# Weight-stream caching and DMA issue times reworked, FFN2 norm hoisted into the preceding FFN1, X loads and output stores split per chunk, start-up DMAs gated

A Trainium2 kernel in raw Bass for eight cores, reviewed for correctness before it was run.

## The reference

~~~python
import math
import jax, jax.numpy as jnp
from jax import lax
import numpy as np
D_MODEL = 1024
BATCH = 2
SEQ = 8192
DEPTH = 1
D_FF = 2816
D_CONV = D_MODEL
CONV_WIDTH = 31
HEAD_DIM = 64
N_HEADS = D_MODEL // HEAD_DIM
N_KV_HEADS = 4
GROUP = N_HEADS // N_KV_HEADS
WINDOW = 128
ROPE_THETA = 10000.0
EPS = 1e-6
LN_EPS = 1e-5
NEG_INF = -1e30
SPLITS = (D_CONV, D_CONV, N_HEADS * HEAD_DIM, N_KV_HEADS * HEAD_DIM, N_KV_HEADS * HEAD_DIM, D_MODEL, D_MODEL)
D_IN = sum(SPLITS)
kernel_name = "hybrid_macaron_conv_swa_gated_block"
def rmsnorm(x, g):
    xf = x.astype(jnp.float32)
    y = xf * lax.rsqrt(jnp.mean(xf * xf, axis=-1, keepdims=True) + EPS)
    return (y * g.astype(jnp.float32)).astype(x.dtype)
def layernorm(x, g, b):
    xf = x.astype(jnp.float32)
    mu = jnp.mean(xf, axis=-1, keepdims=True)
    var = jnp.mean(jnp.square(xf - mu), axis=-1, keepdims=True)
    y = (xf - mu) * lax.rsqrt(var + LN_EPS)
    return (y * g.astype(jnp.float32) + b.astype(jnp.float32)).astype(x.dtype)
def swiglu(x, w_gate, w_up, w_down):
    return (jax.nn.silu(x @ w_gate) * (x @ w_up)) @ w_down
def rope(x, positions):
    half = HEAD_DIM // 2
    inv_freq = ROPE_THETA ** (-jnp.arange(half, dtype=jnp.float32) / half)
    ang = positions.astype(jnp.float32)[..., None] * inv_freq
    cos = jnp.cos(ang)[:, :, None, :]
    sin = jnp.sin(ang)[:, :, None, :]
    xf = x.astype(jnp.float32)
    x1, x2 = xf[..., :half], xf[..., half:]
    out = jnp.concatenate([x1 * cos - x2 * sin, x2 * cos + x1 * sin], axis=-1)
    return out.astype(x.dtype)
def causal_depthwise_conv(u, w, b):
    out = lax.conv_general_dilated(
        u, w[:, None, :].astype(u.dtype), window_strides=(1,),
        padding=((CONV_WIDTH - 1, 0),),
        dimension_numbers=("NWC", "WIO", "NWC"),
        feature_group_count=u.shape[-1])
    return out + b.astype(u.dtype)
def conformer_conv_branch(glu_a, glu_b, dw_w, dw_b, ln_g, ln_b, w_proj):
    u = glu_a * jax.nn.sigmoid(glu_b)
    u = causal_depthwise_conv(u, dw_w, dw_b)
    u = jax.nn.silu(layernorm(u, ln_g, ln_b))
    return u @ w_proj
def band(t):
    B, S = t.shape[:2]
    nb = S // WINDOW
    tb = t.reshape(B, nb, WINDOW, N_KV_HEADS, HEAD_DIM)
    prev = jnp.pad(tb[:, :-1], ((0, 0), (1, 0), (0, 0), (0, 0), (0, 0)))
    return jnp.concatenate([prev, tb], axis=2)
def sliding_window_gqa_sinks(q, k, v, sinks):
    B, S = q.shape[:2]
    nb = S // WINDOW
    qb = q.reshape(B, nb, WINDOW, N_KV_HEADS, GROUP, HEAD_DIM)
    kb, vb = band(k), band(v)
    scores = jnp.einsum("bnqkgd,bnskd->bnkgqs", qb, kb).astype(jnp.float32) * (HEAD_DIM ** -0.5)
    qi = jnp.arange(WINDOW)[:, None]
    sj = jnp.arange(2 * WINDOW)[None, :] - WINDOW
    rel = qi - sj
    allowed = (rel >= 0) & (rel < WINDOW)
    blk = jnp.arange(nb)[:, None, None]
    allowed = allowed[None] & ((blk > 0) | (sj[None] >= 0))
    scores = jnp.where(allowed[None, :, None, None], scores, NEG_INF)
    sink = sinks.astype(jnp.float32).reshape(N_KV_HEADS, GROUP)[None, None, :, :, None, None]
    m = jnp.maximum(jnp.max(scores, axis=-1, keepdims=True), sink)
    p = jnp.exp(scores - m)
    probs = p / (jnp.sum(p, axis=-1, keepdims=True) + jnp.exp(sink - m))
    out = jnp.einsum("bnkgqs,bnskd->bnqkgd", probs.astype(v.dtype), vb)
    return out.reshape(B, S, N_HEADS * HEAD_DIM)
def setup_inputs(seed: int = 0) -> dict:
    key = jax.random.key(seed)
    ks = jax.random.split(key, 24)
    f32 = jnp.float32
    def w(k, shape, fan_in):
        return jax.random.normal(k, shape, f32) * (fan_in ** -0.5)
    def gain(k, n):
        return 1.0 + 0.02 * jax.random.normal(k, (DEPTH, n), f32)
    def small(k, shape):
        return 0.02 * jax.random.normal(k, shape, f32)
    x = jax.random.normal(ks[0], (BATCH, SEQ, D_MODEL), f32)
    positions = jnp.broadcast_to(jnp.arange(SEQ, dtype=jnp.int32)[None, :], (BATCH, SEQ))
    return {
        "x": x,
        "positions": positions,
        "ffn1_norm": gain(ks[1], D_MODEL),
        "ffn1_w_gate": w(ks[2], (DEPTH, D_MODEL, D_FF), D_MODEL),
        "ffn1_w_up": w(ks[3], (DEPTH, D_MODEL, D_FF), D_MODEL),
        "ffn1_w_down": w(ks[4], (DEPTH, D_FF, D_MODEL), D_FF),
        "mix_norm": gain(ks[5], D_MODEL),
        "w_in": w(ks[6], (DEPTH, D_MODEL, D_IN), D_MODEL),
        "conv_dw_w": w(ks[7], (DEPTH, CONV_WIDTH, D_CONV), CONV_WIDTH),
        "conv_dw_b": small(ks[8], (DEPTH, D_CONV)),
        "conv_ln_g": gain(ks[9], D_CONV),
        "conv_ln_b": small(ks[10], (DEPTH, D_CONV)),
        "conv_w_proj": w(ks[11], (DEPTH, D_CONV, D_MODEL), D_CONV),
        "attn_sinks": 0.5 * jax.random.normal(ks[12], (DEPTH, N_HEADS), f32),
        "attn_w_o": w(ks[13], (DEPTH, N_HEADS * HEAD_DIM, D_MODEL), N_HEADS * HEAD_DIM),
        "gate_b": small(ks[14], (DEPTH, 2 * D_MODEL)),
        "w_out": w(ks[15], (DEPTH, D_MODEL, D_MODEL), D_MODEL),
        "ffn2_norm": gain(ks[16], D_MODEL),
        "ffn2_w_gate": w(ks[17], (DEPTH, D_MODEL, D_FF), D_MODEL),
        "ffn2_w_up": w(ks[18], (DEPTH, D_MODEL, D_FF), D_MODEL),
        "ffn2_w_down": w(ks[19], (DEPTH, D_FF, D_MODEL), D_FF),
        "final_norm": 1.0 + 0.02 * jax.random.normal(ks[20], (D_MODEL,), f32),
    }
def reference(x, positions, ffn1_norm, ffn1_w_gate, ffn1_w_up, ffn1_w_down, mix_norm, w_in,
              conv_dw_w, conv_dw_b, conv_ln_g, conv_ln_b, conv_w_proj, attn_sinks, attn_w_o,
              gate_b, w_out, ffn2_norm, ffn2_w_gate, ffn2_w_up, ffn2_w_down, final_norm):
    B, S, _ = x.shape
    bounds = np.cumsum(SPLITS)[:-1].tolist()
    for l in range(DEPTH):
        x = x + 0.5 * swiglu(rmsnorm(x, ffn1_norm[l]), ffn1_w_gate[l], ffn1_w_up[l], ffn1_w_down[l])
        h = rmsnorm(x, mix_norm[l])
        proj = h @ w_in[l]
        glu_a, glu_b, q, k, v, g_conv, g_attn = jnp.split(proj, bounds, axis=-1)
        conv_out = conformer_conv_branch(glu_a, glu_b, conv_dw_w[l], conv_dw_b[l],
                                         conv_ln_g[l], conv_ln_b[l], conv_w_proj[l])
        q = rope(q.reshape(B, S, N_HEADS, HEAD_DIM), positions)
        k = rope(k.reshape(B, S, N_KV_HEADS, HEAD_DIM), positions)
        v = v.reshape(B, S, N_KV_HEADS, HEAD_DIM)
        attn_out = sliding_window_gqa_sinks(q, k, v, attn_sinks[l]) @ attn_w_o[l]
        gb_conv, gb_attn = jnp.split(gate_b[l], 2)
        merged = (jax.nn.sigmoid(g_conv + gb_conv) * conv_out
                  + jax.nn.sigmoid(g_attn + gb_attn) * attn_out)
        x = x + merged @ w_out[l]
        x = x + 0.5 * swiglu(rmsnorm(x, ffn2_norm[l]), ffn2_w_gate[l], ffn2_w_up[l], ffn2_w_down[l])
    return rmsnorm(x, final_norm)
~~~

## The kernel before

This version passed the check below.

Parts that the change does not touch are left out, as marked.

~~~python
import numpy as np
import concourse.bass as bass
import concourse.mybir as mybir
from concourse.bass_utils import run_bass_kernel_spmd
from contextlib import ExitStack
from functools import partial
F32, BF16, I32 = mybir.dt.float32, mybir.dt.bfloat16, mybir.dt.int32
AF = mybir.ActivationFunctionType
ALU = mybir.AluOpType
D = 1024; DFF = 2816; NFC = 22; SEQ = 8192; BATCH = 2
TOK = 2048; HALO = 128; TL = TOK + HALO; NT = 512
CW = 31; EPS = 1e-6; LN_EPS = 1e-5
NEG = -1.0e30
RW = 28 + NT
PI = float(np.pi); TWO_PI = float(2 * np.pi)
NBLK_A = 78
SAME_ENGINE_SYNC = True
LO, HI = 0.10, 0.85
SPAN = {0: (0.12, 0.95), 1: (0.12, 0.85), 2: (0.12, 0.85), 3: (0.12, 0.95)}
C_FFN1, C_MIX, C_FFN2, C_FIN, C_DWB, C_LNG, C_LNB, C_GBC, C_GBA = range(9)
class Sem:
    def __init__(self, h):
        self.h = h
        self.n = 0
class Eng:
    def __init__(self, e, sem, typ=0.1):
        self.e = e
        self.sem = sem
        self.known = {}
        self.no_self = False
        self.typ = typ
        self.now = 0.0
        self.pool = []
    def wait(self, sem, val):
        if val <= 0:
            return
        if sem is self.sem:
            if val > sem.n or not SAME_ENGINE_SYNC or self.no_self:
                return
        if self.known.get(sem, 0) >= val:
            return
        self.e.wait_ge(sem.h, val)
        self.known[sem] = val
class Buf:
    __slots__ = ("w", "r", "psum", "pw", "pr", "alias")
    def __init__(self, psum=False):
        self.w = {}
        self.r = {}
# ... lines 49 to 68 left out
def emit_op(eng, fn, rd=(), wr=()):
# ... lines 70 to 72 left out
    eng.sem.n += 1
    inst.then_inc(eng.sem.h, 1)
    ev = eng.sem.n
    for b in wr:
        b.w = {eng.sem: ev}
        b.r = {}
    for b in rd:
        if b.r.get(eng.sem, 0) < ev:
            b.r[eng.sem] = ev
def emit_dma(q, dsem, moves, rd=(), wr=()):
    for s, v in _deps(rd, wr, None).items():
        q.wait(s, v)
# ... lines 85 to 93 left out
class Task:
    __slots__ = ("eng", "ops", "t", "lat", "key", "left", "succ", "ready", "start", "end", "uses", "seq", "after")
    def __init__(self, eng, key, seq):
        self.eng = eng
        self.ops = []
# ... lines 99 to 103 left out
        self.ready = 0.0
        self.uses = []
        self.seq = seq
        self.after = set()
class Use:
    def __init__(self, stream, key, prev):
        self.stream = stream
        self.prev = prev
        self.key = key
        self.left = 0
        self.at = None
        self.end = 0.0
        self.slot = None
        self.buf = None
class Plan:
    def __init__(self):
        self.tasks = []
        self.key = 0.0
        self.open = None
    def join(self, on):
        self.open = [] if on else None
    def _task(self, eng):
        if self.open is not None:
            if not self.open:
                self.open.append(Task(eng, self.key, len(self.tasks)))
                self.tasks.append(self.open[0])
            return self.open[0]
        k = Task(eng, self.key, len(self.tasks))
        self.tasks.append(k)
        return k
    def _link(self, k, rd, wr):
        for b in rd:
            k.after.update(b.pw)
        for b in wr:
            for c in (b,) + b.alias:
                k.after.update(c.pw)
                k.after.update(c.pr)
        for b in wr:
            b.pw = [k]
            b.pr = []
        for b in rd:
            if k not in b.pr:
                b.pr.append(k)
    def op(self, eng, fn, rd=(), wr=(), t=None, use=None):
# ... lines 148 to 153 left out
        self._link(k, rd, wr)
    def dma(self, q, dsem, moves, rd=(), wr=(), t=5.0):
        k = self._task(q)
        k.ops.append((1, dsem, tuple(rd), tuple(wr), moves))
# ... lines 158 to 160 left out
    def schedule(self, engines):
        for k in self.tasks:
            k.after.discard(k)
            k.left = len(k.after)
            for a in k.after:
                a.succ.append(k)
        for k in self.tasks:
            if k.left == 0:
                k.eng.pool.append(k)
        order = []
        while len(order) < len(self.tasks):
            best = None
            for e in engines:
                c = None
                for k in e.pool:
                    s = max(e.now, k.ready)
                    for u in k.uses:
                        s = max(s, u.stream.when(u))
                    v = (max(s, e.now + 0.15), k.key, k.seq, k)
                    if c is None or v[:3] < c[:3]:
                        c = v
                if c is not None and (best is None or c[:3] < best[:3]):
                    best = c
            k = best[3]
            assert best[0] < 1.0e8
            e = k.eng
            s = max(e.now, k.ready)
            for u in k.uses:
                s = max(s, u.stream.when(u))
                u.stream.take(u)
            k.start, k.end = s, s + k.t
            e.now = k.end
            for u in k.uses:
                u.left -= 1
                u.end = max(u.end, k.end)
            e.pool.remove(k)
            order.append(k)
            for n in k.succ:
                n.left -= 1
                n.ready = max(n.ready, k.end + k.lat + (0.02 if n.eng is e else 0.25))
                if n.left == 0:
                    n.eng.pool.append(n)
        return order
class Stream:
    def __init__(self, chan, q, hq, slots, bufs, sems, ssems, hsems, src, cache, first, occ):
        self.first, self.occ = first, occ
        self.chan = chan
        self.q, self.hq, self.slots, self.bufs = q, hq, slots, bufs
        self.sems, self.ssems, self.hsems, self.src, self.cache = sems, ssems, hsems, src, cache
        self.depth = len(slots)
        self.uses = []
        self.seen = {}
        self.tail = {}
        self.issue = []
    def use(self, key, who="F"):
        u = self.tail[who] = Use(self, key, self.tail.get(who))
        return u
    def _arrive(self, u):
        i = len(self.uses)
        t = self.first[min(i, self.depth - 1)]
        if i >= self.depth:
            p = self.uses[i - self.depth]
            if p.left:
                return 1.0e9, 1.0e9
            t = p.end
        occ = self.occ[u.key in self.seen]
        return t, max(t, self.chan[0]) + occ + 2.5
    def when(self, u):
        if u.prev is not None and u.prev.at is None:
            return 1.0e9
        return u.at if u.at is not None else self._arrive(u)[1]
    def take(self, u):
        if u.at is None:
            t, u.at = self._arrive(u)
            self.chan[0] = u.at - 2.5
            self.issue.append(t)
            self.seen[u.key] = self.seen.get(u.key, 0) + 1
            self.uses.append(u)
    def events(self):
        out = []
        held = {}
        for j, u in enumerate(self.uses):
            s = j % self.depth
            u.slot, u.buf = self.slots[s], self.bufs[s]
            out.append((self.issue[j] + 0.001, 1, lambda j=j, u=u, s=s: self._load(j, u, s, held)))
            if u.key not in held and self.seen[u.key] > 1:
                out.append((min(u.at + 0.5, u.end), 0, lambda u=u, s=s: self._store(u, s, held)))
                held[u.key] = None
        held.clear()
        return out
    def _view(self, s, ap):
        t = self.slots[s]
        return t if ap.shape[1] == t.shape[1] else t[:, 0:ap.shape[1]]
    def _load(self, j, u, s, held):
        if u.key in held:
            src = self.cache(u.key)
            emit_dma(self.hq, self.hsems[s], [(self._view(s, src), src)], (held[u.key],), (self.bufs[s],))
        else:
            src = self.src(u.key)
            emit_dma(self.q, self.sems[s], [(self._view(s, src), src)], (), (self.bufs[s],))
    def _store(self, u, s, held):
        dst = self.cache(u.key)
        held[u.key] = Buf()
        emit_dma(self.hq, self.ssems[s], [(dst, self._view(s, dst))], (self.bufs[s],), (held[u.key],))
def emit(order, streams):
    events = []
    for st in streams:
        events += st.events()
    events.sort(key=lambda v: v[:2])
    i = 0
    for k in order:
        while i < len(events) and events[i][0] <= k.start:
            events[i][2]()
            i += 1
        for kind, a, rd, wr, b in k.ops:
            if kind:
                emit_dma(k.eng, a, b, rd, wr)
            else:
                emit_op(k.eng, a, rd if b is None else rd + (b.buf,), wr)
    assert i == len(events)
class Banks:
    def __init__(self, items):
        self.items = items
        self.i = 0
    def get(self):
        r = self.items[self.i % len(self.items)]
        self.i += 1
        return r
def build_nc():
# ... lines 290 to 305 left out
    with ExitStack() as es:
        def sb(name, shape, dtype):
            return es.enter_context(nc.sbuf_tensor(name, shape, dtype))
        def mksem(name):
            return Sem(es.enter_context(nc.semaphore(name)))
        PE = Eng(nc.tensor, mksem("s_pe"), 0.217)
        PE.no_self = True
        ACT = Eng(nc.scalar, mksem("s_act"), 0.62)
        DVE = Eng(nc.vector, mksem("s_dve"), 0.7)
        POOL = Eng(nc.gpsimd, mksem("s_pool"), 1.28)
        SP = Eng(nc.sync, mksem("s_sp"))
        G = Plan()
        op, dma = G.op, G.dma
        tt, stt, ts = nc.vector.tensor_tensor, nc.vector.scalar_tensor_tensor, nc.vector.tensor_scalar
        act, ptt, mm = nc.scalar.activation, nc.gpsimd.tensor_tensor, nc.tensor.matmul
        def bufs(n):
            return [Buf() for _ in range(n)]
        X = [sb(f"X{i}", [128, 8, NT], F32) for i in range(2)]; X_b = [bufs(8) for _ in range(2)]
# ... lines 324 to 330 left out
        V = sb("V", [128, 5, 256], BF16); V_b = bufs(5)
        uT = sb("uT", [128, 3, NT], BF16); uT_b = bufs(3)
        NRR = 3
        RR = [sb(f"RR{i}", [128, 4, RW], BF16) for i in range(NRR)]; RR_b = bufs(NRR)
        RR_s = [mksem(f"s_rr{i}") for i in range(NRR)]
        ush_b = bufs(8); ush_s = [mksem(f"s_ush{i}") for i in range(3)]
        NA = 6
# ... lines 338 to 341 left out
        ND = 5
        wdd = [sb(f"wd{i}", [128, 11, 128], BF16) for i in range(ND)]; wd_b = bufs(ND)
        wd_s = [mksem(f"s_wd{i}") for i in range(ND)]
        wd_ss = [mksem(f"s_wds{i}") for i in range(ND)]
        wd_hs = [mksem(f"s_wdh{i}") for i in range(ND)]
        tmF = Banks([(sb(f"tf{i}", [128, NT], F32), Buf()) for i in range(4)])
        tmM = Banks([(sb(f"tm{i}", [128, NT], F32), Buf()) for i in range(4)])
        sqt = Banks([(sb(f"sq{i}", [128, NT], BF16), Buf()) for i in range(2)])
        accF, accL, accQ = [(sb(f"acc{i}", [128, NT], F32), Buf()) for i in range(3)]
        S = sb("S", [128, 8, 260], F32); S_b = bufs(2)
        Pr = sb("P", [128, 8, 256], BF16); Pr_b = bufs(2)
        PTs = Banks([(sb(f"PT{i}", [128, 1024], BF16), Buf()) for i in range(2)])
        sm = Banks([(sb(f"sm{i}", [128, 4, 4], F32), bufs(4)) for i in range(3)])
        cos_t = sb("cos_t", [128, NT], F32); cos_b = Buf()
        sin_t = sb("sin_t", [128, NT], F32); sin_b = Buf()
        masks = sb("masks_sb", [128, 2, 256], BF16); masks_b = Buf()
        ident = sb("ident_sb", [128, 128], BF16); ident_b = Buf()
        pswap = sb("pswap_sb", [128, 128], BF16); pswap_b = Buf()
        ones = sb("ones_sb", [128, 128], BF16); ones_b = Buf()
        onesf = sb("onesf_sb", [128, 128], F32); onesf_b = Buf()
        cols = sb("cols_sb", [128, 9, 8], F32); cols_b = Buf()
        hcols = sb("hcols_sb", [128, 9, 8], F32); hcols_b = Buf()
        misc = sb("misc_sb", [128, 32], F32); misc_b = Buf()
        sink8 = sb("sink8_sb", [128, 16], F32); sink8_b = Buf()
        cflat = cvo[:].rearrange("p a b -> p (a b)")
        Xh = cflat[:, 0:1024].rearrange("p (a b) -> p a b", a=8); Xh_b = bufs(8)
        xnh = S[:].rearrange("p a b -> p (a b)")[:, 0:512].bitcast(BF16).rearrange("p (a b) -> p a b", a=8); xnh_b = bufs(8)
        Hhh = cflat[:, 1536:2944].bitcast(BF16).rearrange("p (a b) -> p a b", a=NFC); Hhh_b = bufs(NFC)
        cos_h = S[:, 2, 0:128]; cosh_b = Buf()
        sin_h = S[:, 2, 128:256]; sinh_b = Buf()
        accH = (cflat[:, 3200:3328], Buf())
        s_x = [mksem(f"s_x{i}") for i in range(4)]
        s_xh = mksem("s_xh")
        s_pos = [mksem(f"s_pos{i}") for i in range(2)]
        ushh_b = bufs(8); ushh_s = [mksem(f"s_ushh{i}") for i in range(2)]
        uh = S[:, 3, 0:128].bitcast(BF16).rearrange("p (a b) -> p a b", a=2); uh_b = bufs(2)
        s_out = [mksem(f"s_out{i}") for i in range(4)]
        ps = [es.enter_context(nc.psum_tensor(f"ps{i}", [128, NT], F32)) for i in range(8)]
        ps_b = [Buf(psum=True) for _ in range(8)]
        every = [(ps[i], ps_b[i]) for i in range(8)]
        bF = Banks(every[0:3])
        bM5 = Banks(every[3:8])
        bS = Banks(every[3:6])
        bT = Banks(every[6:7])
        bV = every[7]
        b8 = Banks(every)
        def cdma(q, name, dst, src, buf):
            dma(q, mksem("s_c_" + name), [(dst, src)], wr=(buf,))
        def alias(news, olds):
            for b in news:
                b.alias = tuple(olds)
        def asrc(key):
            if key[0] == "W":
                return w2_d[key[1]].rearrange("p (a b) -> p a b", a=4)
            return wall_d[key[1]].rearrange("p (a b) -> p a b", a=8)
        def acache(key):
            if key[0] == "W":
                return wac_d[NBLK_A + key[1]][:, 0:1024].rearrange("p (a b) -> p a b", a=4)
            return wac_d[key[1]].rearrange("p (a b) -> p a b", a=8)
        def dsrc(key):
            return wd_d[key[1]].rearrange("p (j c) -> p j c", j=11)
        def dcache(key):
            return wdc_d[key[1]].rearrange("p (j c) -> p j c", j=11)
        chan = [0.0]
        SA = Stream(chan, POOL, SP, [w[:] for w in wa], wa_b, wa_s, wa_ss, wa_hs, asrc, acache, [0.0, 0.0, 0.0, 14.0, 18.0, 22.0], (5.1, 1.6))
        SD = Stream(chan, POOL, SP, [w[:] for w in wdd], wd_b, wd_s, wd_ss, wd_hs, dsrc, dcache, [60.0, 66.0, 72.0, 78.0, 84.0], (3.5, 1.1))
        alias(cvo_b, Xh_b + Hhh_b + [accH[1]])
        alias(S_b, xnh_b + uh_b + [cosh_b, sinh_b])
        def ACTF(out, in_, func, rd, wr, t=None, **kw):
            op(ACT, partial(act, out=out, in_=in_, func=func, **kw), rd, wr, t)
        def STT(out, in0, scalar, in1, op0, op1, rd, wr, t=None):
            op(DVE, partial(stt, out=out, in0=in0, scalar=scalar, in1=in1, op0=op0, op1=op1), rd, wr, t)
        def TS(out, in0, s1, s2, op0, rd, wr, t=None, op1=None):
            if op1 is None:
                op(DVE, partial(ts, out=out, in0=in0, scalar1=s1, scalar2=s2, op0=op0), rd, wr, t)
            else:
                op(DVE, partial(ts, out=out, in0=in0, scalar1=s1, scalar2=s2, op0=op0, op1=op1), rd, wr, t)
        def TT(out, in0, in1, o, rd, wr, t=None):
            op(DVE, partial(tt, out=out, in0=in0, in1=in1, op=o), rd, wr, t)
        def PTT(out, in0, in1, o, rd, wr, t=None):
            op(POOL, partial(ptt, out=out, in0=in0, in1=in1, op=o), rd, wr, t)
        def COPY(out, in_, rd, wr, t=None):
            op(DVE, partial(nc.vector.tensor_copy, out=out, in_=in_), rd, wr, t)
        def MM(out, lhsT, rhs, start, stop, rd, wr, t=None):
            op(PE, partial(mm, out, lhsT=lhsT, rhs=rhs, start=start, stop=stop), rd, wr, t)
        def MMW(out, use, pick, rhs, start, stop, rd, wr, t=None):
            op(PE, lambda: mm(out, lhsT=pick(use.slot), rhs=rhs, start=start, stop=stop), rd, wr, t, use)
        def load_x(t):
            b0 = HALO + t * NT
            for h in range(4):
                dma(ACT if t == 0 and h % 2 else SP, s_x[h],
                    [(X[t % 2][:, 2 * h:2 * h + 2, :], xT_d[256 * h:256 * h + 256, b0:b0 + NT].rearrange("(c p) t -> p c t", p=128))],
                    wr=X_b[t % 2][2 * h:2 * h + 2], t=8.0)
        def proj(pst, pb, use, sub, rhs_t, rhs_bufs, N):
            G.join(True)
            for kc in range(8):
                MMW(pst[:, 0:N], use, lambda s, kc=kc: s[:, kc, sub * 128:(sub + 1) * 128], rhs_t[:, kc, 0:N], kc == 0, kc == 7,
                    rhs_bufs[kc] if isinstance(rhs_bufs[kc], list) else [rhs_bufs[kc]], (pb,), t=N / 2360)
            G.join(False)
        def sq_acc(acc, first, src, sbuf, N=NT, tm=None):
            a_t, a_b = acc
            if first:
                ACTF(a_t[:, 0:N], src, AF.Square, (sbuf,), (a_b,))
            else:
                t_t, t_b = tm.get()
                ACTF(t_t[:, 0:N], src, AF.Square, (sbuf,), (t_b,))
                PTT(a_t[:, 0:N], a_t[:, 0:N], t_t[:, 0:N], ALU.add, (a_b, t_b), (a_b,))
        def rstd(acc, bank, N=NT, sums=None):
            a_t, a_b = acc
            if sums is None:
                pst, pb = bank
                MM(pst[:, 0:N], onesf[:], a_t[:, 0:N], True, True, (onesf_b, a_b), (pb,), t=0.9)
            else:
                pst, pb = sums
            G.join(True)
            ACTF(pst[:, 0:N], pst[:, 0:N], AF.Ln, (pb, misc_b), (pb,), t=1.9, scale=1.0 / D, bias=misc[:, 2:3])
            ACTF(pst[:, 0:N], pst[:, 0:N], AF.Exp, (pb,), (pb,), t=1.9, scale=-0.5)
            G.join(False)
            return pst, pb
        def sums_pe(x_t, x_bufs, bank, N):
            pst, pb = bank
            for c in range(8):
                s_t, s_b = sqt.get()
                ACTF(s_t[:, 0:N], x_t[:, c, 0:N], AF.Square, (x_bufs[c],), (s_b,))
                MM(pst[:, 0:N], ones[:], s_t[:, 0:N], c == 0, c == 7, (ones_b, s_b), (pb,))
        def normed(inv, gcol, x_t, x_bufs, out_t, out_bufs, N=NT):
            a_t, a_b = inv
            for c in range(8):
                STT(out_t[:, c, 0:N], x_t[:, c, 0:N], cols[:, gcol, c:c + 1], a_t[:, 0:N], ALU.mult, ALU.mult,
                    (x_bufs[c], cols_b, a_b), (out_bufs[c],), t=0.74 * N / 512)
        def ffn_part(use, xn_t, xn_bufs, banks, tm, out, obuf, N, spread):
            pg, pgb = banks.get()
            proj(pg, pgb, use, 0, xn_t, xn_bufs, N)
# ... lines 475 to 489 left out
        def f_spread():
            return flow["base"] >= 0 and LO <= flow["done"] / flow["total"] <= HI
        def ffn_gu(f, banks, halo=False):
            for fc in range(NFC):
                use = SA.use(("A", (56 if f else 0) + fc))
                ffn_part(use, xnF, xnF_b, banks, tmF, Hh[:, fc, :], H_b[fc], NT, f_spread())
                if halo:
                    ffn_part(use, xnh, xnh_b, banks, tmM, Hhh[:, fc, :], Hhh_b[fc], HALO, False)
                f_step(3.46)
        def ffn_down(f, t, banks, acc, halo=False, hacc=None):
            x_t, x_bufs = X[t % 2], X_b[t % 2]
            for dc in range(8):
                pst, pb = banks.get()
                if halo:
                    ph, phb = banks.get()
                for h in range(2):
                    use = SD.use(("D", (f * 8 + dc) * 2 + h))
                    G.join(True)
                    for j in range(11):
                        fc = 11 * h + j
                        MMW(pst[:, :], use, lambda s, j=j: s[:, j, :], Hh[:, fc, :], fc == 0, fc == NFC - 1, (H_b[fc],), (pb,))
                        if halo:
                            MMW(ph[:, 0:HALO], use, lambda s, j=j: s[:, j, :], Hhh[:, fc, :], fc == 0, fc == NFC - 1,
                                (Hhh_b[fc],), (phb,), t=0.06)
                    G.join(False)
                    f_step(2.4)
                STT(x_t[:, dc, :], pst[:, :], 0.5, x_t[:, dc, :], ALU.mult, ALU.add, (pb, x_bufs[dc]), (x_bufs[dc],))
                sq_acc(acc, dc == 0, x_t[:, dc, :], x_bufs[dc], tm=tmF)
                if halo:
                    STT(Xh[:, dc, :], ph[:, 0:HALO], 0.5, Xh[:, dc, :], ALU.mult, ALU.add, (phb, Xh_b[dc]), (Xh_b[dc],), t=0.3)
                    sq_acc(hacc, dc == 0, Xh[:, dc, :], Xh_b[dc], N=HALO, tm=tmM)
        def f_a(t):
            x_t, x_bufs = X[t % 2], X_b[t % 2]
            banks = bF if t else b8
            if t > 1:
                load_x(t)
            bk = banks.get()
            sums_pe(x_t, x_bufs, bk, NT)
            inv = rstd(accF, None, NT, sums=bk)
            normed(inv, C_FFN1, x_t, x_bufs, xnF, xnF_b)
            if t == 0:
                bk = banks.get()
                sums_pe(Xh, Xh_b, bk, HALO)
                inv = rstd(accH, None, HALO, sums=bk)
                normed(inv, C_FFN1, Xh, Xh_b, xnh, xnh_b, HALO)
            ffn_gu(0, banks, t == 0)
            ffn_down(0, t, banks, accF, t == 0, accH)
        def f_b(t):
            x_t, x_bufs = X[t % 2], X_b[t % 2]
            banks = bF if t < 3 else b8
            inv = rstd(accL, banks.get())
            normed(inv, C_FFN2, x_t, x_bufs, xnF, xnF_b)
            ffn_gu(1, banks)
            ffn_down(1, t, banks, accF)
            inv = rstd(accF, banks.get())
            o0 = t * NT
            normed(inv, C_FIN, x_t, x_bufs, x_t, x_bufs)
            for h in range(4):
                dma(SP, s_out[h], [(outT_d[256 * h:256 * h + 256, o0:o0 + NT].rearrange("(c p) t -> p c t", p=128),
                                    x_t[:, 2 * h:2 * h + 2, :])], rd=x_bufs[2 * h:2 * h + 2], t=8.0)
        def load_pos(base, N, c_t, c_b):
            dma(SP, s_pos[N == NT], [(c_t[:, 0:N].bitcast(I32), pos_d[:, base:base + N])], wr=(c_b,))
        def rope_tables(N, c_t, c_b, s_t, s_b):
            a_t, a_b = tmM.get()
            i_t, i_b = tmM.get()
            r_t, r_b = tmM.get()
            w_t, w_b = tmM.get()
            a, r, w, i32 = a_t[:, 0:N], r_t[:, 0:N], w_t[:, 0:N], i_t[:, 0:N].bitcast(I32)
            f = 0.7 * N / 512
            COPY(a, c_t[:, 0:N].bitcast(I32), (c_b,), (a_b,), f)
            TS(a, a, misc[:, 0:1], None, ALU.mult, (a_b, misc_b), (a_b,), f)
            TS(i32, a, 1.0 / TWO_PI, None, ALU.mult, (a_b,), (i_b,), f)
            COPY(r, i32, (i_b,), (r_b,), f)
            STT(r, r, -TWO_PI, a, ALU.mult, ALU.add, (r_b, a_b), (r_b,), f)
            TS(w, r, PI, -TWO_PI, ALU.is_gt, (r_b,), (w_b,), f, ALU.mult)
            TT(r, r, w, ALU.add, (r_b, w_b), (r_b,), f)
            TS(r, r, -PI, PI, ALU.max, (r_b,), (r_b,), f, ALU.min)
            STT(w, r, -1.0, r, ALU.mult, ALU.max, (r_b,), (w_b,), f)
            G.join(True)
            ACTF(s_t[:, 0:N], r, AF.Sin, (r_b, misc_b), (s_b,), 1.9, scale=misc[:, 1:2])
            ACTF(c_t[:, 0:N], w, AF.Sin, (w_b, misc_b), (c_b,), 1.9, scale=-1.0, bias=misc[:, 4:5])
            G.join(False)
        def rope_start(use, sub, xn_t, xn_bufs, N):
            pa, pab = bM5.get()
            proj(pa, pab, use, sub, xn_t, xn_bufs, N)
            qb, qbb = sqt.get()
            ACTF(qb[:, 0:N], pa[:, 0:N], AF.Copy, (pab,), (qbb,))
            return pa, pab, qb, qbb
        def rope_finish(item, c_t, c_b, s_t, s_b, out, obufs, N):
            pa, pab, qb, qbb = item
            pr, prb = bM5.get()
            MM(pr[:, 0:N], pswap[:], qb[:, 0:N], True, True, (pswap_b, qbb), (prb,))
            t1, t1b = tmM.get()
# ... lines 583 to 586 left out
        def kv(t):
# ... lines 588 to 591 left out
            uk, uv = SA.use(("A", 22), "M"), SA.use(("A", 23), "M")
            def vproj(slot, xn_t, xn_bufs, c0):
                pst, pb = bM5.get()
                G.join(True)
                for kc in range(8):
                    op(PE, lambda kc=kc: mm(pst[:, 0:256], lhsT=xn_t[:, kc, c0:c0 + 128], rhs=uv.slot[:, kc, 0:256],
                                            start=(kc == 0), stop=(kc == 7)), (xn_bufs[kc],), (pb,), 0.11, uv)
                G.join(False)
                ACTF(V[:, slot, :], pst[:, 0:256], AF.Copy, (pb,), (V_b[slot],), t=0.4)
            main = [rope_start(uk, gp, xnM, xnM_b, NT) for gp in range(2)]
            halo = []
            for bl in range(4):
                vproj(1 + bl, xnM, xnM_b, bl * 128)
                if bl < 2:
                    rope_finish(main[bl], cos_t, cos_b, sin_t, sin_b, kT[:, bl, 128:640], (kT_b[bl][1],), NT)
                elif t == 0:
                    halo.append(rope_start(uk, bl - 2, xnh, xnh_b, HALO))
            if t == 0:
                for gp in range(2):
                    rope_finish(halo[gp], cos_h, cosh_b, sin_h, sinh_b, kT[:, gp, 0:128], (kT_b[gp][0],), HALO)
                vproj(0, xnh, xnh_b, 0)
        def glu(cc, base, halo):
            use = SA.use(("A", 28 + cc), "M")
            parts = [(xnM, xnM_b, NT, uT[:, cc % 3, :], uT_b[cc % 3], base, ush_s[cc % 3], ush_b[cc])]
            if halo:
                parts.append((xnh, xnh_b, HALO, uh[:, cc % 2, :], uh_b[cc % 2], 0, ushh_s[cc % 2], ushh_b[cc]))
            for xn_t, xn_bufs, N, u_t, u_b, c0, sem, db in parts:
                pa, pab = bM5.get()
                pb_, pbb = bM5.get()
                proj(pb_, pbb, use, 1, xn_t, xn_bufs, N)
                t_t, t_b = tmM.get()
                ACTF(t_t[:, 0:N], pb_[:, 0:N], AF.Tanh, (pbb,), (t_b,), scale=0.5)
                proj(pa, pab, use, 0, xn_t, xn_bufs, N)
                STT(u_t, t_t[:, 0:N], 1.0, pa[:, 0:N], ALU.add, ALU.mult, (t_b, pab), (u_b,))
                dma(SP, sem, [(ush_d[cc][:, c0:c0 + N], u_t)], rd=(u_b,), wr=(db,), t=4.0)
        def u_in(cc, base):
            dma(SP, RR_s[cc % NRR], [(RR[cc % NRR][32 * k:32 * k + 32, :, :],
                                      ush_d[cc][:, base - 31 + k:base - 31 + k + RW].rearrange("(g c) t -> c g t", g=4)) for k in range(4)],
                rd=(ush_b[cc], ushh_b[cc]), wr=(RR_b[cc % NRR],), t=6.0)
        def conv(cc, a1, a2):
            use = SA.use(("W", cc), "M")
            pc, pcb = bM5.get()
            G.join(True)
            for j in range(8):
                for g in range(4):
                    MMW(pc[32 * g:32 * g + 32, :], use, lambda s, j=j, g=g: s[:, g, j * 32:j * 32 + 32],
                        RR[cc % NRR][:, g, 4 * j:4 * j + NT], j == 0, j == 7, (RR_b[cc % NRR],), (pcb,), t=0.058)
            G.join(False)
            TS(cvo[:, cc, :], pc[:, :], 0.5, cols[:, C_DWB, cc:cc + 1], ALU.mult, (pcb, cols_b), (cvo_b[cc],), None, ALU.add)
            if cc == 1:
                PTT(a1[0][:], cvo[:, 0, :], cvo[:, 1, :], ALU.add, (cvo_b[0], cvo_b[1]), (a1[1],))
            elif cc > 1:
                PTT(a1[0][:], a1[0][:], cvo[:, cc, :], ALU.add, (a1[1], cvo_b[cc]), (a1[1],))
            sq_acc(a2, cc == 0, cvo[:, cc, :], cvo_b[cc], tm=tmM)
        def ln_sums(a1, a2):
            p1, p1b = bM5.get()
            p2, p2b = bM5.get()
            MM(p1[:, :], onesf[:], a1[0][:], True, True, (onesf_b, a1[1]), (p1b,), 0.9)
            MM(p2[:, :], onesf[:], a2[0][:], True, True, (onesf_b, a2[1]), (p2b,), 0.9)
            m_t, m_b = tmM.get()
            ACTF(m_t[:], p1[:, :], AF.Square, (p1b,), (m_b,), scale=1.0 / D)
            STT(m_t[:], p2[:, :], 1.0 / D, m_t[:], ALU.mult, ALU.subtract, (p2b, m_b), (m_b,))
            G.join(True)
            ACTF(m_t[:], m_t[:], AF.Ln, (m_b, misc_b), (m_b,), 1.9, bias=misc[:, 3:4])
            ACTF(a2[0][:], m_t[:], AF.Exp, (m_b,), (a2[1],), 1.9, scale=-0.5)
            G.join(False)
            STT(a1[0][:], p1[:, :], -1.0 / D, a2[0][:], ALU.mult, ALU.mult, (p1b, a2[1]), (a1[1],))
        def ln_apply(cc, a1, a2):
            y = cvo[:, cc, :]
            PTT(y, y, a2[0][:], ALU.mult, (cvo_b[cc], a2[1]), (cvo_b[cc],))
# ... lines 662 to 725 left out
        def m_rest(t):
# ... lines 727 to 767 left out
            for dc in range(8):
                key(back + (1.0 - back) * dc / 12)
                ug, up = SA.use(("A", 36 + 2 * dc), "M"), SA.use(("A", 37 + 2 * dc), "M")
                gates = []
                for k, col in ((0, C_GBC), (1, C_GBA)):
                    pg, pgb = bM5.get()
                    proj(pg, pgb, ug, k, xnM, xnM_b, NT)
                    s_t, s_b = tmM.get()
                    ACTF(s_t[:], pg[:, :], AF.Tanh, (pgb, hcols_b), (s_b,), scale=0.5, bias=hcols[:, col, dc:dc + 1])
                    gates.append((s_t, s_b))
                for k, (rhs, rb) in enumerate(((cT, cT_b), (qa, qa_b))):
                    pp, ppb = bM5.get()
                    proj(pp, ppb, up, k, rhs, rb, NT)
                    s_t, s_b = gates[k]
                    STT(s_t[:], s_t[:], 1.0, pp[:, :], ALU.add, ALU.mult, (s_b, ppb), (s_b,))
                PTT(mg[dc], gates[0][0][:], gates[1][0][:], ALU.add, (gates[0][1], gates[1][1]), (cvo_b[dc],))
            for dc in range(8):
                key(back + (1.0 - back) * (8 + dc / 2) / 12)
                if dc % 2 == 0:
                    uo = SA.use(("A", 52 + dc // 2), "M")
                pst, pb = bM5.get()
                G.join(True)
                for kc in range(8):
                    MMW(pst[:, :], uo, lambda s, kc=kc, d=dc % 2: s[:, kc, d * 128:d * 128 + 128], mg[kc], kc == 0, kc == 7, (cvo_b[kc],), (pb,))
                G.join(False)
                STT(x_t[:, dc, :], pst[:, :], 0.5, x_t[:, dc, :], ALU.mult, ALU.add, (pb, x_bufs[dc]), (x_bufs[dc],))
                sq_acc(accL, dc == 0, x_t[:, dc, :], x_bufs[dc], tm=tmM)
        def f_period(base, total):
            flow.update(base=base, done=0.0, total=total)
            G.key = base
        G.key = -1.0
        load_x(0)
        cdma(SP, "misc", misc[:], misc_d, misc_b)
        cdma(SP, "cols", cols[:], cols_d, cols_b)
        dma(SP, s_xh, [(Xh, xT_d[:, 0:HALO].rearrange("(c p) t -> p c t", p=128))], wr=Xh_b)
        op(DVE, partial(nc.vector.memset, ones[:], 1.0), (), (ones_b,), 0.2)
        op(DVE, partial(nc.vector.memset, onesf[:], 1.0), (), (onesf_b,), 0.2)
        TS(hcols[:], cols[:], 0.5, None, ALU.mult, (cols_b,), (hcols_b,), 0.2)
        TS(sink8[:], misc[:, 16:32], 8.0, None, ALU.mult, (misc_b,), (sink8_b,), 0.2)
        f_period(-1.0, 145.0)
        f_a(0)
        G.key = -0.9
        load_x(1)
        load_pos(0, HALO, cos_h, cosh_b)
        load_pos(HALO, NT, cos_t, cos_b)
        cdma(POOL, "ident", ident[:], ident_d, ident_b)
        cdma(POOL, "pswap", pswap[:], pswap_d, pswap_b)
        cdma(POOL, "masks", masks[:], masks_d, masks_b)
        G.key = -0.6
        rope_tables(HALO, cos_h, cosh_b, sin_h, sinh_b)
        rope_tables(NT, cos_t, cos_b, sin_t, sin_b)
        for t in range(4):
            m_norm(t)
            f_period(float(t), 230.0 if t in (1, 2) else 115.0)
            if t:
                f_b(t - 1)
            G.key = float(t)
            m_rest(t)
            if t < 3:
                G.key = flow["base"] + flow["done"] / flow["total"]
                f_a(t + 1)
        f_period(4.0, 115.0)
        f_b(3)
        order = G.schedule((PE, ACT, DVE, POOL, SP))
        emit(order, (SA, SD))
        for s_ in s_out:
            SP.wait(s_, s_.n)
    return nc
def _pack_shared(inp):
# ... lines 837 to 911 left out
    return dict(wall=wall, wd=wd, cols=cols, w2=w2, misc=misc, ident=ident, pswap=pswap)
def _masks(first):
    q = np.arange(128)[:, None]
    s = np.arange(128)[None, :]
# ... lines 916 to 920 left out
_NC_CACHE = {}
# ... lines 922 to 950 left out
~~~

## The change

The change smooths DMA traffic and keeps the tensor engine fed. Half of the weight blocks are written to the bf16 cache on their second use instead of their first, and loads and stores are emitted closer to the time they are needed. The second FFN's norm for the middle tiles is computed between the gate/up and down halves of the next tile's first FFN, so the tensor engine has work during it. Input loads and output stores are split into eight chunks, output goes through temporaries instead of in place, and start-up DMAs are delayed behind more urgent ones.

~~~diff
--- before.py
+++ after.py
@@ -15,9 +15,9 @@
 PI = float(np.pi); TWO_PI = float(2 * np.pi)
 NBLK_A = 78
 SAME_ENGINE_SYNC = True
 LO, HI = 0.10, 0.85
-SPAN = {0: (0.12, 0.95), 1: (0.12, 0.85), 2: (0.12, 0.85), 3: (0.12, 0.95)}
+SPAN = {0: (0.12, 0.95), 1: (0.06, 0.5), 2: (0.06, 0.5), 3: (0.12, 0.95)}
 C_FFN1, C_MIX, C_FFN2, C_FIN, C_DWB, C_LNG, C_LNB, C_GBC, C_GBA = range(9)
 class Sem:
     def __init__(self, h):
         self.h = h
@@ -112,8 +112,10 @@
         self.key = key
         self.left = 0
         self.at = None
         self.end = 0.0
+        self.first = 1.0e9
+        self.stored = self.cached = False
         self.slot = None
         self.buf = None
 class Plan:
     def __init__(self):
@@ -191,8 +193,9 @@
             k.start, k.end = s, s + k.t
             e.now = k.end
             for u in k.uses:
                 u.left -= 1
+                u.first = min(u.first, k.start)
                 u.end = max(u.end, k.end)
             e.pool.remove(k)
             order.append(k)
             for n in k.succ:
@@ -201,11 +204,10 @@
                 if n.left == 0:
                     n.eng.pool.append(n)
         return order
 class Stream:
-    def __init__(self, chan, q, hq, slots, bufs, sems, ssems, hsems, src, cache, first, occ):
-        self.first, self.occ = first, occ
-        self.chan = chan
+    def __init__(self, chan, q, hq, slots, bufs, sems, ssems, hsems, src, cache, first, occ, gate=()):
+        self.chan, self.first, self.occ, self.gate = chan, first, occ, gate
         self.q, self.hq, self.slots, self.bufs = q, hq, slots, bufs
         self.sems, self.ssems, self.hsems, self.src, self.cache = sems, ssems, hsems, src, cache
         self.depth = len(slots)
         self.uses = []
@@ -214,17 +216,22 @@
         self.issue = []
     def use(self, key, who="F"):
         u = self.tail[who] = Use(self, key, self.tail.get(who))
         return u
+    def keep(self, key):
+        return 2 if key[0] != "W" and key[1] % 2 else 1
     def _arrive(self, u):
         i = len(self.uses)
         t = self.first[min(i, self.depth - 1)]
         if i >= self.depth:
             p = self.uses[i - self.depth]
             if p.left:
                 return 1.0e9, 1.0e9
             t = p.end
-        occ = self.occ[u.key in self.seen]
+            if p.stored:
+                t = max(t, p.at + 10.0)
+        n, m = self.seen.get(u.key, 0), self.keep(u.key)
+        occ = self.occ[n >= m] + (self.occ[2] if n == m - 1 else 0.0)
         return t, max(t, self.chan[0]) + occ + 2.5
     def when(self, u):
         if u.prev is not None and u.prev.at is None:
             return 1.0e9
@@ -233,32 +240,39 @@
         if u.at is None:
             t, u.at = self._arrive(u)
             self.chan[0] = u.at - 2.5
             self.issue.append(t)
-            self.seen[u.key] = self.seen.get(u.key, 0) + 1
+            n, m = self.seen.get(u.key, 0), self.keep(u.key)
+            u.stored, u.cached = n == m - 1, n >= m
+            self.seen[u.key] = n + 1
             self.uses.append(u)
     def events(self):
         out = []
         held = {}
+        times = []
+        for j, u in enumerate(self.uses):
+            lead = 14.0 if u.cached else 26.0
+            times.append(max(self.issue[j] + 0.5, u.first - lead) if j >= self.depth else self.issue[j])
         for j, u in enumerate(self.uses):
             s = j % self.depth
             u.slot, u.buf = self.slots[s], self.bufs[s]
-            out.append((self.issue[j] + 0.001, 1, lambda j=j, u=u, s=s: self._load(j, u, s, held)))
-            if u.key not in held and self.seen[u.key] > 1:
-                out.append((min(u.at + 0.5, u.end), 0, lambda u=u, s=s: self._store(u, s, held)))
-                held[u.key] = None
-        held.clear()
+            out.append((times[j], 1, lambda j=j, u=u, s=s: self._load(j, u, s, held)))
+            if u.stored:
+                at = u.at + 6.0
+                if j + self.depth < len(times):
+                    at = min(at, times[j + self.depth] - 0.3)
+                out.append((max(at, times[j] + 0.1), 2, lambda u=u, s=s: self._store(u, s, held)))
         return out
     def _view(self, s, ap):
         t = self.slots[s]
         return t if ap.shape[1] == t.shape[1] else t[:, 0:ap.shape[1]]
     def _load(self, j, u, s, held):
-        if u.key in held:
+        if u.cached:
             src = self.cache(u.key)
             emit_dma(self.hq, self.hsems[s], [(self._view(s, src), src)], (held[u.key],), (self.bufs[s],))
         else:
             src = self.src(u.key)
-            emit_dma(self.q, self.sems[s], [(self._view(s, src), src)], (), (self.bufs[s],))
+            emit_dma(self.q, self.sems[s], [(self._view(s, src), src)], self.gate if j == 0 else (), (self.bufs[s],))
     def _store(self, u, s, held):
         dst = self.cache(u.key)
         held[u.key] = Buf()
         emit_dma(self.hq, self.ssems[s], [(dst, self._view(s, dst))], (self.bufs[s],), (held[u.key],))
@@ -369,14 +383,14 @@
         Hhh = cflat[:, 1536:2944].bitcast(BF16).rearrange("p (a b) -> p a b", a=NFC); Hhh_b = bufs(NFC)
         cos_h = S[:, 2, 0:128]; cosh_b = Buf()
         sin_h = S[:, 2, 128:256]; sinh_b = Buf()
         accH = (cflat[:, 3200:3328], Buf())
-        s_x = [mksem(f"s_x{i}") for i in range(4)]
+        s_x = [mksem(f"s_x{i}") for i in range(8)]
         s_xh = mksem("s_xh")
         s_pos = [mksem(f"s_pos{i}") for i in range(2)]
         ushh_b = bufs(8); ushh_s = [mksem(f"s_ushh{i}") for i in range(2)]
         uh = S[:, 3, 0:128].bitcast(BF16).rearrange("p (a b) -> p a b", a=2); uh_b = bufs(2)
-        s_out = [mksem(f"s_out{i}") for i in range(4)]
+        s_out = [mksem(f"s_out{i}") for i in range(8)]
         ps = [es.enter_context(nc.psum_tensor(f"ps{i}", [128, NT], F32)) for i in range(8)]
         ps_b = [Buf(psum=True) for _ in range(8)]
         every = [(ps[i], ps_b[i]) for i in range(8)]
         bF = Banks(every[0:3])
@@ -384,10 +398,10 @@
         bS = Banks(every[3:6])
         bT = Banks(every[6:7])
         bV = every[7]
         b8 = Banks(every)
-        def cdma(q, name, dst, src, buf):
-            dma(q, mksem("s_c_" + name), [(dst, src)], wr=(buf,))
+        def cdma(q, name, dst, src, buf, after=()):
+            dma(q, mksem("s_c_" + name), [(dst, src)], rd=after, wr=(buf,))
         def alias(news, olds):
             for b in news:
                 b.alias = tuple(olds)
         def asrc(key):
@@ -402,10 +416,10 @@
             return wd_d[key[1]].rearrange("p (j c) -> p j c", j=11)
         def dcache(key):
             return wdc_d[key[1]].rearrange("p (j c) -> p j c", j=11)
         chan = [0.0]
-        SA = Stream(chan, POOL, SP, [w[:] for w in wa], wa_b, wa_s, wa_ss, wa_hs, asrc, acache, [0.0, 0.0, 0.0, 14.0, 18.0, 22.0], (5.1, 1.6))
-        SD = Stream(chan, POOL, SP, [w[:] for w in wdd], wd_b, wd_s, wd_ss, wd_hs, dsrc, dcache, [60.0, 66.0, 72.0, 78.0, 84.0], (3.5, 1.1))
+        SA = Stream(chan, POOL, SP, [w[:] for w in wa], wa_b, wa_s, wa_ss, wa_hs, asrc, acache, [8.0, 8.0, 8.0, 18.0, 20.0, 22.0], (3.6, 1.6, 1.7), (X_b[0][5],))
+        SD = Stream(chan, POOL, SP, [w[:] for w in wdd], wd_b, wd_s, wd_ss, wd_hs, dsrc, dcache, [60.0, 66.0, 72.0, 78.0, 84.0], (2.5, 1.1, 1.2))
         alias(cvo_b, Xh_b + Hhh_b + [accH[1]])
         alias(S_b, xnh_b + uh_b + [cosh_b, sinh_b])
         def ACTF(out, in_, func, rd, wr, t=None, **kw):
             op(ACT, partial(act, out=out, in_=in_, func=func, **kw), rd, wr, t)
@@ -425,14 +439,13 @@
         def MM(out, lhsT, rhs, start, stop, rd, wr, t=None):
             op(PE, partial(mm, out, lhsT=lhsT, rhs=rhs, start=start, stop=stop), rd, wr, t)
         def MMW(out, use, pick, rhs, start, stop, rd, wr, t=None):
             op(PE, lambda: mm(out, lhsT=pick(use.slot), rhs=rhs, start=start, stop=stop), rd, wr, t, use)
-        def load_x(t):
+        def load_x(t, after=()):
             b0 = HALO + t * NT
-            for h in range(4):
-                dma(ACT if t == 0 and h % 2 else SP, s_x[h],
-                    [(X[t % 2][:, 2 * h:2 * h + 2, :], xT_d[256 * h:256 * h + 256, b0:b0 + NT].rearrange("(c p) t -> p c t", p=128))],
-                    wr=X_b[t % 2][2 * h:2 * h + 2], t=8.0)
+            for c in range(8):
+                dma(ACT if t == 0 and c % 2 else SP, s_x[c], [(X[t % 2][:, c, :], xT_d[128 * c:128 * c + 128, b0:b0 + NT])],
+                    rd=after, wr=(X_b[t % 2][c],), t=7.0)
         def proj(pst, pb, use, sub, rhs_t, rhs_bufs, N):
             G.join(True)
             for kc in range(8):
                 MMW(pst[:, 0:N], use, lambda s, kc=kc: s[:, kc, sub * 128:(sub + 1) * 128], rhs_t[:, kc, 0:N], kc == 0, kc == 7,
@@ -517,39 +530,47 @@
                 sq_acc(acc, dc == 0, x_t[:, dc, :], x_bufs[dc], tm=tmF)
                 if halo:
                     STT(Xh[:, dc, :], ph[:, 0:HALO], 0.5, Xh[:, dc, :], ALU.mult, ALU.add, (phb, Xh_b[dc]), (Xh_b[dc],), t=0.3)
                     sq_acc(hacc, dc == 0, Xh[:, dc, :], Xh_b[dc], N=HALO, tm=tmM)
+        def f_a_norm(t, bk):
+            x_t, x_bufs = X[t % 2], X_b[t % 2]
+            sums_pe(x_t, x_bufs, bk, NT)
+            inv = rstd(accF, None, NT, sums=bk)
+            normed(inv, C_FFN1, x_t, x_bufs, xnF, xnF_b)
+        def f_b_norm(t, bk):
+            inv = rstd(accL, bk)
+            normed(inv, C_FFN2, X[t % 2], X_b[t % 2], xnF, xnF_b)
         def f_a(t):
-            x_t, x_bufs = X[t % 2], X_b[t % 2]
             banks = bF if t else b8
             if t > 1:
                 load_x(t)
-            bk = banks.get()
-            sums_pe(x_t, x_bufs, bk, NT)
-            inv = rstd(accF, None, NT, sums=bk)
-            normed(inv, C_FFN1, x_t, x_bufs, xnF, xnF_b)
+            f_a_norm(t, banks.get())
             if t == 0:
                 bk = banks.get()
                 sums_pe(Xh, Xh_b, bk, HALO)
                 inv = rstd(accH, None, HALO, sums=bk)
                 normed(inv, C_FFN1, Xh, Xh_b, xnh, xnh_b, HALO)
             ffn_gu(0, banks, t == 0)
+            keep = G.key
+            if t > 1:
+                f_b_norm(t - 1, bM5.get())
+            G.key = keep
             ffn_down(0, t, banks, accF, t == 0, accH)
         def f_b(t):
             x_t, x_bufs = X[t % 2], X_b[t % 2]
             banks = bF if t < 3 else b8
-            inv = rstd(accL, banks.get())
-            normed(inv, C_FFN2, x_t, x_bufs, xnF, xnF_b)
+            if t in (0, 3):
+                f_b_norm(t, banks.get())
             ffn_gu(1, banks)
             ffn_down(1, t, banks, accF)
-            inv = rstd(accF, banks.get())
+            inv, invb = rstd(accF, banks.get())
             o0 = t * NT
-            normed(inv, C_FIN, x_t, x_bufs, x_t, x_bufs)
-            for h in range(4):
-                dma(SP, s_out[h], [(outT_d[256 * h:256 * h + 256, o0:o0 + NT].rearrange("(c p) t -> p c t", p=128),
-                                    x_t[:, 2 * h:2 * h + 2, :])], rd=x_bufs[2 * h:2 * h + 2], t=8.0)
-        def load_pos(base, N, c_t, c_b):
-            dma(SP, s_pos[N == NT], [(c_t[:, 0:N].bitcast(I32), pos_d[:, base:base + N])], wr=(c_b,))
+            for c in range(8):
+                o_t, o_b = (tmM if t == 3 and c % 2 else tmF).get()
+                STT(o_t[:], x_t[:, c, :], cols[:, C_FIN, c:c + 1], inv[:, :], ALU.mult, ALU.mult, (x_bufs[c], cols_b, invb), (o_b,), t=0.74)
+                dma(SP, s_out[c], [(outT_d[128 * c:128 * c + 128, o0:o0 + NT], o_t[:])], rd=(o_b,), t=6.0)
+        def load_pos(base, N, c_t, c_b, after=()):
+            dma(SP, s_pos[N == NT], [(c_t[:, 0:N].bitcast(I32), pos_d[:, base:base + N])], rd=after, wr=(c_b,))
         def rope_tables(N, c_t, c_b, s_t, s_b):
             a_t, a_b = tmM.get()
             i_t, i_b = tmM.get()
             r_t, r_b = tmM.get()
@@ -622,13 +643,13 @@
                 t_t, t_b = tmM.get()
                 ACTF(t_t[:, 0:N], pb_[:, 0:N], AF.Tanh, (pbb,), (t_b,), scale=0.5)
                 proj(pa, pab, use, 0, xn_t, xn_bufs, N)
                 STT(u_t, t_t[:, 0:N], 1.0, pa[:, 0:N], ALU.add, ALU.mult, (t_b, pab), (u_b,))
-                dma(SP, sem, [(ush_d[cc][:, c0:c0 + N], u_t)], rd=(u_b,), wr=(db,), t=4.0)
+                dma(SP, sem, [(ush_d[cc][:, c0:c0 + N], u_t)], rd=(u_b,), wr=(db,), t=6.0)
         def u_in(cc, base):
             dma(SP, RR_s[cc % NRR], [(RR[cc % NRR][32 * k:32 * k + 32, :, :],
                                       ush_d[cc][:, base - 31 + k:base - 31 + k + RW].rearrange("(g c) t -> c g t", g=4)) for k in range(4)],
-                rd=(ush_b[cc], ushh_b[cc]), wr=(RR_b[cc % NRR],), t=6.0)
+                rd=(ush_b[cc], ushh_b[cc]), wr=(RR_b[cc % NRR],), t=8.0)
         def conv(cc, a1, a2):
             use = SA.use(("W", cc), "M")
             pc, pcb = bM5.get()
             G.join(True)
@@ -795,23 +816,23 @@
         def f_period(base, total):
             flow.update(base=base, done=0.0, total=total)
             G.key = base
         G.key = -1.0
+        cdma(SP, "misc", misc[:], misc_d, misc_b)
+        cdma(ACT, "cols", cols[:], cols_d, cols_b)
         load_x(0)
-        cdma(SP, "misc", misc[:], misc_d, misc_b)
-        cdma(SP, "cols", cols[:], cols_d, cols_b)
-        dma(SP, s_xh, [(Xh, xT_d[:, 0:HALO].rearrange("(c p) t -> p c t", p=128))], wr=Xh_b)
+        dma(SP, s_xh, [(Xh, xT_d[:, 0:HALO].rearrange("(c p) t -> p c t", p=128))], wr=Xh_b, t=16.0)
         op(DVE, partial(nc.vector.memset, ones[:], 1.0), (), (ones_b,), 0.2)
         op(DVE, partial(nc.vector.memset, onesf[:], 1.0), (), (onesf_b,), 0.2)
         TS(hcols[:], cols[:], 0.5, None, ALU.mult, (cols_b,), (hcols_b,), 0.2)
         TS(sink8[:], misc[:, 16:32], 8.0, None, ALU.mult, (misc_b,), (sink8_b,), 0.2)
         f_period(-1.0, 145.0)
         f_a(0)
         G.key = -0.9
-        load_x(1)
-        load_pos(0, HALO, cos_h, cosh_b)
-        load_pos(HALO, NT, cos_t, cos_b)
-        cdma(POOL, "ident", ident[:], ident_d, ident_b)
+        load_pos(0, HALO, cos_h, cosh_b, (H_b[4],))
+        load_pos(HALO, NT, cos_t, cos_b, (H_b[4],))
+        load_x(1, (H_b[8],))
+        cdma(POOL, "ident", ident[:], ident_d, ident_b, (H_b[11],))
         cdma(POOL, "pswap", pswap[:], pswap_d, pswap_b)
         cdma(POOL, "masks", masks[:], masks_d, masks_b)
         G.key = -0.6
         rope_tables(HALO, cos_h, cosh_b, sin_h, sinh_b)
~~~

## The check

The check is the build for the chip, then a run in the instruction-level simulator with its race detector on. The run must end, and the outputs must be finite and agree with the reference within bounds. The ways it can end:

A. it passes
B. a data race: two accesses to the same memory (SBUF, PSUM or DRAM) that nothing orders, a PSUM bank conflict among them
C. a semaphore race: a wait that different increments can meet, or an increment or clear that is not ordered with a wait and can change what the wait sees
D. deadlock or hang: instructions wait on each other for ever, whether the build finds the cycle, the simulator stops, or the run times out
E. NaN or inf turns up in an output or on the way
F. wrong values: finite, but they differ from the reference by more than the check allows
G. a read of memory that was never written or still holds another tile's data, or an access out of bounds
H. the build refuses the kernel: no space, an operand or instruction that the hardware rules do not allow, or a check of the builder such as low-precision accumulation
I. the chip stops the program with an error

## The review, before the run

**Weight slots (most altered, least trusted).** A load must be emitted after every task of the slot's previous use `p` and before the first task of its own use.
- `_arrive` returns 1e9 while `p.left` is nonzero, then gives `t = p.end` or later. The load event sits at `max(self.issue[j] + 0.5, u.first - lead)`.
- The scheduler's emitted starts can step back by only about 0.15, from the `e.now + 0.15` term. The last task of `p` is therefore already out at `p.end + 0.5`.
- `u.at` is at least `issue + 1.1 + 2.5`, and `u.first >= u.at`. Both arms of the max are below `u.first`, so the load precedes its readers. For `j < depth` the time is `first[...]`, also below `u.at`.

**Store against the slot's next load.** The store is at `max(min(u.at + 6, times[j+depth] - 0.3), times[j] + 0.1)`.
- `times[j] <= u.first <= u.end`, and `times[j+depth] >= u.end + 0.5`. The second bound is thus at least `times[j] + 0.2`, and the store always falls strictly between the two loads.
- The store registers as a reader of `bufs[s]`, so the next load waits for its completion. Stores on one `ssems[s]` therefore never overlap.

**Cache validity.** `keep` is 1 or 2 and every key has four uses, one per token tile.
- Odd A/D keys run source, source plus store, cached, cached. Other keys run source plus store, then cached three times.
- Reuse of a key is a whole phase later, far beyond `u.at + 6`, so `held[u.key]` exists. The cached load lists it in `rd` and waits for the store.
- All stores belong to first or second uses, so `assert i == len(events)` holds.

**Hoisted norm.** `f_b_norm(t - 1, bM5.get())` runs in `f_a(2)` and `f_a(3)`, covering tiles 1 and 2. `if t in (0, 3)` covers the others, so each tile is normed once.
- `accL` and `X[(t-1)%2]` are final, because `m_rest(t-1)` precedes `f_a(t)` in the plan. The next `accL` write is in `m_rest(t)`.
- `xnF` is written after `ffn_gu(0)` has read it. `ffn_down` reads only `Hh`, and the next `xnF` reader is `f_b(t-1)`.
- The bank comes from `every[3:8]` and uses the same `Buf` objects as `bS`, `bT` and `bV`, so PE, ACT and DVE accesses stay ordered. The PSUM page of the Trainium skill makes unordered access to one bank and quadrant an error.
- The extra `get()` shifts the later `bM5` rotation. That would matter only if left-out attention code held a rotating bank across use of a fixed one. The visible users consume within the rotation.

**Schedule deadlock.** The new F-on-M dependency needs `m_rest(t-1)` and `ffn_gu(0)`. Neither needs slots held by `m_rest(t)`, whose weight uses start only after `ffn_down` and `m_norm(t)`. Emitted waits name only earlier emitted events, so the gates on `H_b[4]`, `H_b[8]`, `H_b[11]` and `X_b[0][5]` cannot form a cycle.

**Semaphores.**
- `s_x[c]` serves both X buffers. `load_x(1, (H_b[8],))` is ordered after every tile-0 chunk through the norm, so the 16 and 32 counts cannot mix. The DMA page of the skill warns about two in-flight DMAs sharing one semaphore.
- `s_out[c]` repeats once per tile. Between repeats the `tmF` tile is rewritten, and that write waits for the earlier DMA.
- The final loop waits on all eight `s_out`. Eight more semaphores leave the visible total near 70 of the 256 on the core, of which some are reserved.

**Output path.** `o_t` is [128, 512] F32 and matches `outT_d[128 * c:128 * c + 128, o0:o0 + NT]`. Chunk `c + 4` waits for chunk `c`'s DMA through `o_b`. X is no longer written in place, and `load_x(t)` still waits for its DVE readers.

**Other checks, safe.**
- `X[t % 2][:, c, :]` matches its 128-row source.
- `Stream` arguments line up, and `occ` has three entries where index 2 is read.
- `f_a` no longer needs `x_t`.
- `SPAN` looks like a priority-only setting, though its reader is left out.
- Arithmetic and dtypes are unchanged, with no new SBUF.

Chances: A 88, B 3, C 2, D 2, E 0.5, F 3, G 1, H 0.5, I 0.

Forecast: A

## The result

The version passed the check. It also gave the right result on a Trainium2 chip.

## Which parts matter

Each of these was run through the same check:

- the change without its part at lines 245 to 373 (from `out.append((self.issue[j] + 0.001, 1, lambda j=j, u=u, s=s: self._load`) of the kernel before: was refused by the build ("IndexError: list index out of range /   line 963, in kernel: nc = build_nc() /   line 821, in build_nc: load_x(0)")

## Why

The pass and the correct chip result are given. The reasons below are traced from code. One run with a part left out touches them, and only lightly.

**Slot reuse.** Slot `j % depth` must be reloaded after the last reader of use `p`.
- `_arrive` returns 1.0e9 while `p.left` is nonzero and afterwards at least `p.end`.
- The load is placed at `max(self.issue[j] + 0.5, u.first - lead)`, so 0.5 or more after `p.end`. The scheduler picks the smallest `max(s, e.now + 0.15)`, so emitted starts fall back by at most about 0.15. Every reader of `p` is already emitted.
- `u.at` exceeds the issue time by at least 1.1 + 2.5, so `issue + 0.5` lies below `u.first`; the other arm does too. The load precedes its own readers.
- Using `u.first - lead` without the `issue + 0.5` floor could emit a load among the old block's readers. Those emitted later would read the wrong weights. Not run.

**Cache store.** It needs to fall between two loads of one slot.
- `times[j] <= u.first <= u.end` and `times[j + self.depth] >= u.end + 0.5`. The limit `times[j + self.depth] - 0.3` is therefore above `times[j] + 0.2`, while the floor is `times[j] + 0.1`.
- That limit does not bind as the code stands: after a stored block `_arrive` puts the slot's next issue at `p.at + 10.0` or later, so the next load is at least 10.5 after `u.at`. Without both, a store at `u.at + 6.0` could follow that load and cache another block. Not run.
- `u.cached` needs `n >= m` and the store is at `n == m - 1`, so the storing use is the earlier one, and the visible keys return a tile later with many other uses between. `held[u.key]` then exists (a missing entry would have stopped the build with a KeyError), and the cached load lists it in its reads. `keep` returns 1 or 2, so every store falls in a key's first two uses.

**Hoisted norm.** `f_a(2)` and `f_a(3)` norm tiles 1 and 2; `if t in (0, 3)` covers the others.
- In plan order, `m_rest(t-1)` finishes `accL` and X before `f_a(t)`. `xnF` is rewritten only after `ffn_gu(0, ...)`, and `ffn_down` reads `Hh`.
- A mismatch of the two conditions could leave FFN2 reading the other tile's `xnF`: finite but wrong. Not run.
- The bank from `bM5` carries the same `Buf` objects as the fixed attention banks, so its accesses are tracked. The fused op takes one PSUM input, `inv`, beside SBUF inputs.

**Semaphores.** `s_x[c]` counts chunk `c` of both X buffers. `load_x(1, (H_b[8],))` waits for a result of the norm over all eight tile-0 chunks, so counts 16 and 32 cannot mix. Whether the left-out lines of `emit_dma` also order this is not visible.

**Gates.** `_link` puts the `after` gates into the plan, and the emitter takes dependencies from accesses already emitted. A gate on an unwritten buffer gives no wait. `self.gate` paces the first load and carries no correctness.

**The part left out.** Removing lines 245 to 373 gave "IndexError: list index out of range" at `load_x(0)`. `load_x` then used eight entries of an `s_x` list still four long. This shows that the chunk count and the list length must change together. The build stopped before any event was placed, so it says nothing about event times, `keep` or the store placement.

## On a chip

The stated result includes a right answer on a Trainium2 chip, so what a simulator pass leaves open was met for that result. It does not cover every interleaving: the PSUM page of the Trainium skill says colliding accesses raise an error and can return wrong data, and the tracked `Buf` ordering in the code is what keeps different engines' accesses to one bank apart here.

## The review in hindsight

The forecast of A was right. The deciding step was the bracket on the store: "`times[j] <= u.first <= u.end`, and `times[j+depth] >= u.end + 0.5`", together with the check that the load lies between the last reader of `p` and `u.first`. These turn the rewritten event times into inequalities that hold for every use. The count of norms per tile, `f_a(2)` and `f_a(3)` against `if t in (0, 3)`, closed the other large risk.

One statement is too broad. "Chunk `c + 4` waits for chunk `c`'s DMA through `o_b`" holds for `t < 3`. At `t == 3` the code alternates `tmM` and `tmF`, four tiles each, so no output tile repeats within the eight chunks. It does no harm.

The step "can step back by only about 0.15" was right and named its source, the `e.now + 0.15` term, without the derivation. It follows from the scheduler choosing the smallest `max(s, e.now + 0.15)`.

## What to carry to other kernels

When DMA issue times are moved by a model, write the bounds for each slot as inequalities: last reader and cache store of the old block, next load, first reader of the new block, with each store also after its own block's load. Check that the slack exceeds any step back in the emission order. When a transfer is split into more chunks, lengthen every per-chunk semaphore list with it; here a list left at four made the build fail. When work is hoisted from one function to another, count its executions per tile over both conditions.
